# A change to a kernel

A Trainium2 kernel in Tile. Each change is traced through the code before it is run; then its result is given, and at the end why.

## The inputs

From the reference program:

~~~python
D_MODEL = 1024
BATCH = 1
SEQ = 256
DEPTH = 1
CHUNK = 64
N_MEM = 256
A_HEADS = 8
A_HEAD_DIM = 64
A_WIDTH = A_HEADS * A_HEAD_DIM
DECAY_LORA = 64
AAA_LORA = 64
GATE_LORA = 128
LNX_EPS = 64e-5
B_BLOCKS = 8
B_WIDTH = 512
B_BLOCK_DIM = B_WIDTH // B_BLOCKS
B_CONV = 4
LRU_C = 8.0
X_HEADS = 4
X_HEAD_DIM = D_MODEL // X_HEADS
D_FF = 2816
FFN_CONV = 3
NORM_EPS = 1e-6
RWKV_COLS = 3 * A_WIDTH + DECAY_LORA + AAA_LORA + GATE_LORA
P_IN = RWKV_COLS + 2 * B_WIDTH + 2 * D_MODEL
DEPTH_2 = 2
Q_BLOCK = 128
EPS = 1e-6
NEG_INF = -1e30
ROPE_THETA = 500000.0
RET_THETA = 10000.0
RET_HEADS = 4
RET_DK = 64
RET_DV = 128
MLA_HEADS = 8
MLA_Q_RANK = 256
MLA_KV_RANK = 128
MLA_NOPE = 64
MLA_ROPE = 32
MLA_DV = 64
DIFF_HEADS = 4
DIFF_HD = 64
DIFF_ROT = DIFF_HD // 4
N_BRANCH = 3
BRANCH_WIDTH = 512
CROSS_HEADS = 4
CROSS_HD = D_MODEL // CROSS_HEADS
IN_WIDTH = sum(IN_SPLITS)
_drawn_inputs = setup_inputs
def setup_inputs(seed=0):
    out = dict(first_inputs(seed))
    for name, value in second_inputs(seed + 1).items():
        if name != "x":
            out[name + "_2"] = value
    return out
def setup_inputs(seed=0):
    import zlib
    import numpy as np
    out = dict(_drawn_inputs(seed))
    spreads = {}
    factors = {'k_k': 7.45,
     'lnx_b': 3.18,
     'b_rg_a': 8.0,
     'b_rg_x': 8.0,
     'norm_x_g': 5.622,
     'norm_mem_g': 3.348,
     'ffn_conv_b': 2.949,
     'mla_q_norm_2': 8.0,
     'mla_kv_norm_2': 4.313,
     'diff_lambda_2': 5.016}
    for name, (base, spread) in spreads.items():
        noise = np.random.default_rng([zlib.crc32(name.encode()), seed]).standard_normal(out[name].shape)
        drawn = base * np.exp(spread * noise) if base else spread * noise
        out[name] = __import__('jax').numpy.asarray(drawn.astype(out[name].dtype))
    for name, factor in factors.items():
        out[name] = (out[name] * factor).astype(out[name].dtype)
    return out
~~~

## The kernel

This version passes the check below. Parts that the changes do not touch are left out, as marked.

~~~python
import math
from contextlib import ExitStack
import concourse.bass as bass
import concourse.tile as tile
from concourse import mybir
from concourse._compat import with_exitstack
F32 = mybir.dt.float32
F32R = mybir.dt.float32r
I32 = mybir.dt.int32
AF = mybir.ActivationFunctionType
ALU = mybir.AluOpType
AX = mybir.AxisListType
PSUM = bass.MemoryType.PSUM
D = 1024
KD = 8
T = 256
# ... lines 17 to 22 stand in the diff
LNX_EPS = 64e-5
NEG = -1e30
VEC = [
    ("b_in", 38), ("mu_shift", 14), ("w0", 4), ("a0", 4), ("k_k", 4), ("k_a", 4), ("r_k", 4),
    ("lnx_g", 4), ("lnx_b", 4), ("conv_b_w", 16), ("conv_b_b", 4), ("b_rg_a", 4), ("b_rg_x", 4),
    ("lru_lambda", 4), ("ffn_conv_w", 66), ("ffn_conv_b", 22),
]
VOFF, _o = {}, 0
for _n, _c in VEC:
    VOFF[_n] = _o
    _o += _c
NVEC = _o
TWO_PI, _r = [], 2 * math.pi
for _i in range(3):
    _e = math.floor(math.log2(_r)) - 7
    _p = math.floor(_r / 2.0 ** _e) * 2.0 ** _e
    TWO_PI.append(_p)
    _r -= _p
TWO_PI.append(_r)
# ... lines 42 to 77 left out
class Core:
# ... lines 79 to 88 left out
    def bank(self, tag="p"):
        return self.ps.tile([128, 512], F32, tag=tag, name="b" + tag, bufs=2)
    def wide(self, i):
        return self.ps.tile([128, 1024], F32, tag="a%d" % i, name="a%d" % i, bufs=1)
    def s4(self, shape, dtype=F32, name="s4"):
        return self.sl4.tile(shape, dtype, tag="s4", name=name)
# ... lines 95 to 98 left out
    def pool(self, name, bufs=1, side=None):
        self.uid += 1
        kw = {} if side is None else {"side": side}
        return self.tc.tile_pool(name="%s%d" % (name, self.uid), bufs=bufs, reuse_waits="tile", **kw)
    def mkR(self, pool):
        def R(name, shape, dtype=F32, bufs=None):
            return pool.tile(shape, dtype, tag=name, name=name, bufs=bufs)
        return R
    def phase(self, pool):
        self.R = self.mkR(pool)
        return self.R
    def merge(self, tiles):
        out = []
        for jj, m in enumerate(tiles):
# ... lines 113 to 119 stand in the diff
        for n in names:
# ... lines 121 to 126 stand in the diff
            self.nc.sync.dma_start(out=t, in_=self.a["cst"][:, o:o + c])
            self.cst[n] = t
    def setup(self):
        nc = self.nc
        self.x0 = self.load_x(self.a["x"][0])
        self.load_const(["ident"])
# ... lines 133 to 135 left out
    def split(self, src, h, l):
        first = self.nc.scalar.copy(out=h, in_=src)
        self.nc.vector.tensor_tensor(out=l, in0=src, in1=h.bitcast(F32), op=ALU.subtract)
        return first.ins
    def weights(self, src, a, b, new=None):
        raw = self.wp.tile([128, a, b], F32, tag="raw", name="raw")
        self.nc.sync.dma_start(out=raw, in_=src)
        new = new or self.mkR(self.wp)
        w = Pair(new("wh", [128, a, b], F32R), new("wl", [128, a, b], F32R))
        self.split(raw, w.h, w.l)
        return w
    def wcols(self, src, c0, n, nk=KD):
        v = src.rearrange("(k p) n -> p k n", p=128)
        step = min(nk, 1024 // n)
        out = []
        for k in range(0, nk, step):
            s = min(step, nk - k)
            w = self.weights(v[:, k:k + s, c0:c0 + n], s, n)
            out += [w[:, i, :] for i in range(s)]
        return out
    def mm3(self, out, a, b, start, stop):
        mm = self.nc.tensor.matmul
        mm(out, a.h, b.h, start=start, stop=False, skip_group_check=True)
        mm(out, a.h, b.l, start=False, stop=False, skip_group_check=True)
        mm(out, a.l, b.h, start=False, stop=stop, skip_group_check=True)
    def mm(self, out, a, b, start=True, stop=True):
        self.nc.tensor.matmul(out, a, b, start=start, stop=stop, skip_group_check=True)
    def fm_pair(self, b, name, bufs):
        p = Pair(self.R(name + "h", [128, 2, T], F32R, bufs), self.R(name + "l", [128, 2, T], F32R, bufs))
        self.split(b.rearrange("p (a c) -> p a c", a=2), p.h, p.l)
        return [p[:, 0, :], p[:, 1, :]]
    def proj_fm(self, w, xt, c0=0, n=2, tag="p"):
        b = self.bank(tag)
# ... lines 169 to 184 left out
        for half in range(2):
# ... lines 186 to 213 left out
    def rstd(self, ss, scale, eps, n=1, post=None):
# ... lines 215 to 225 left out
    def rms(self, x, junk, post=1.0, g=None):
        nc = self.nc
        ss = self.small(2, "ss")
        ag = None if g is None else self.s4([128, D], F32, "ag")
# ... lines 230 to 242 left out
    def normed(self, x, g):
        xn = self.s4([128, D], F32, "xn")
        r, _ = self.rms(x, xn)
# ... lines 246 to 250 left out
    def norm_T(self, xs, gsrc, dst=None):
        nc = self.nc
        g = self.gvec(gsrc)
        xt = dst
        for t in range(2):
            xn = self.normed(xs[t], g)
            if xt is None:
                xt = [Pair(self.s4([128, 4, T], F32R, "xth"), self.s4([128, 4, T], F32R, "xtl")) for _ in range(2)]
            for half in range(2):
                b = self.bank("c")
                for j in range(4):
                    k = half * 4 + j
                    nc.tensor.transpose(b[:, j * 128:(j + 1) * 128], xn[:, k * 128:(k + 1) * 128], self.ident)
                d = xt[half][:, :, t * 128:(t + 1) * 128]
                self.last_copy = self.split(b.rearrange("p (k c) -> p k c", k=4), d.h, d.l)
        return [xt[k // 4][:, k % 4, :] for k in range(KD)]
    def residual(self, xs, acc, gsrc=None, scale=1.0):
        nc = self.nc
# ... lines 269 to 275 stand in the diff
                    nc.vector.tensor_tensor(out=x[:, s], in0=acc[t][:, s], in1=xs[t][:, s], op=ALU.add)
            else:
                r, ag = self.rms(acc[t], x, scale, g)
                for h in range(2):
                    s = slice(h * 512, h * 512 + 512)
                    nc.vector.scalar_tensor_tensor(out=x[:, s], in0=ag[:, s], scalar=r, in1=xs[t][:, s],
                                                   op0=ALU.mult, op1=ALU.add)
            out.append(x)
        return out
    def load_x(self, src):
        xs = []
        for t in range(2):
            x = self.s4([128, D], F32, "x")
            self.nc.sync.dma_start(out=x, in_=src[t * 128:(t + 1) * 128, :])
            xs.append(x)
        return xs
    def ffn(self, xs, gsrc, w_in, w_out, hidden, fill=None):
        xt = self.norm_T(xs, gsrc)
# ... lines 294 to 311 left out
    def swiglu_hidden(self, j, bg, bu):
        nc = self.nc
        sg = self.R("sg", [128, 512])
# ... lines 315 to 318 left out
    def vec(self, name, i):
        o = VOFF[name] + i
        return self.vecs[:, o:o + 1]
    def conv_hidden(self, j, bg, bu):
# ... lines 323 to 325 left out
        for i in range(2):
# ... lines 327 to 329 left out
            nc.scalar.activation(out=c[:, i, :], in_=g, func=AF.Identity, scale=w[2],
                                 bias=self.vec("ffn_conv_b", f))
# ... lines 332 to 339 left out
    def mem_T(self, mem, gsrc, R):
        dst = [Pair(R("mth%d" % i, [128, 4, T], F32R), R("mtl%d" % i, [128, 4, T], F32R)) for i in range(2)]
        return self.norm_T(self.load_x(mem), gsrc, dst)
# ... lines 343 to 352 left out
    def softmax_bank(self, v, n, scale, p):
# ... lines 354 to 356 left out
        nm = self.small(n, "nm")
# ... lines 358 to 365 left out
    def cross(self, xs, gx, w_q, w_o, mt, w_kv, raw=(), mid=None):
        nc = self.nc
        R = self.R
        xt = self.norm_T(xs, gx)
        after = self.last_copy
# ... lines 371 to 393 left out
        def values(h):
# ... lines 395 to 401 left out
            b = self.bank("c")
# ... lines 403 to 407 left out
        for i in range(len(raw), 8):
            get(i)
        for h in range(4 + LAG):
            if h < 4:
                for i in (h, 4 + h):
                    if i < len(raw):
# ... lines 414 to 416 left out
                values(h - LAG)
        if mid:
            mid()
        return self.down_all([outs[h][i] for h in range(4) for i in range(2)], w_o)
# ... lines 421 to 432 stand in the diff
        nc.vector.tensor_scalar(out=out[:, :, 0:1], in0=pb[:, :, 0:1], scalar1=-1.0, scalar2=None, op0=ALU.mult)
        for i in range(2):
            nc.vector.scalar_tensor_tensor(out=out[:, i, :], in0=out[:, i, :], scalar=self.vec("mu_shift", f0 + i),
# ... lines 436 to 450 stand in the diff
        kf, rf = F("kf"), F("rf")
        vf = self.R("i3_%d" % hf, [128, 2, 2, T])[:, 0]
# ... lines 453 to 462 stand in the diff
        I = lambda k: self.R("i%d_%d" % (k, hf), [128, 8, 128])
        I2 = lambda k: self.R("i%d_%d" % (k, hf), [128, 2, 2, T])
        W = lambda: self.wide(hf)
        v8 = lambda b: b.rearrange("p (u c) -> p u c", u=8)
        two = lambda b: b.rearrange("p (i c) -> p i c", i=2)
        flat = lambda t: t.rearrange("p i c -> p (i c)")
        js = [2 * hf, 2 * hf + 1]
        units = [(e, p, j) for e in range(2) for p in range(2) for j in range(2)]
# ... lines 471 to 490 stand in the diff
        for i, j in enumerate(js):
            V.tensor_scalar(out=kk[:, i, :], in0=kf[:, i, :], scalar1=vec("k_k", j), scalar2=None, op0=ALU.mult)
        V.tensor_tensor(out=t, in0=kk, in1=kk, op=ALU.mult)
        b = W()
        for i in range(2):
            mm(b[:, i * T:(i + 1) * T], cst["bd"], t[:, i, :])
        V.tensor_scalar(out=m, in0=two(b[:, 0:512]), scalar1=1e-24, scalar2=None, op0=ALU.max)
        S.activation(out=y, in_=m, func=AF.Ln)
        S.activation(out=y, in_=y, func=AF.Exp, scale=-0.5)
        V.tensor_tensor(out=t, in0=y, in1=y, op=ALU.mult)
        V.scalar_tensor_tensor(out=t, in0=t, scalar=-0.5, in1=m, op0=ALU.mult, op1=ALU.mult)
        V.scalar_tensor_tensor(out=y, in0=t, scalar=1.5, in1=y, op0=ALU.add, op1=ALU.mult)
        V.tensor_tensor(out=kk, in0=kk, in1=y, op=ALU.mult)
        ep, en = m, y
        for i in range(2):
            V.tensor_tensor_scan(out=cl[:, i, :], data0=cst["reset"], data1=lw[:, i, :], initial=0.0,
                                 op0=ALU.mult, op1=ALU.add)
        V.tensor_tensor(out=lw, in0=cl, in1=lw, op=ALU.subtract)
        S.activation(out=lw, in_=lw, func=AF.Exp)
        S.activation(out=ep, in_=cl, func=AF.Exp)
        S.activation(out=en, in_=cl, func=AF.Exp, scale=-1.0)
        ar = Rh("ar", [128, 2, 2, 2, 128])
        for p in range(2):
            V.scalar_tensor_tensor(out=ar[:, :, p, 0, :], in0=kk[:, :, tok(p)], scalar=-1.0, in1=lw[:, :, tok(p)],
                                   op0=ALU.mult, op1=ALU.mult)
# ... lines 516 to 526 stand in the diff
        for i, j in enumerate(js):
            V.scalar_tensor_tensor(out=bon[:, i, :], in0=rf[:, i, :], scalar=vec("r_k", j), in1=kf[:, i, :],
                                   op0=ALU.mult, op1=ALU.mult)
        V.tensor_tensor(out=kf, in0=kf, in1=en, op=ALU.mult)
        b = W()
        for i in range(2):
            mm(b[:, i * T:(i + 1) * T], cst["bd"], bon[:, i, :])
        V.tensor_tensor(out=bon, in0=two(b[:, 0:512]), in1=vf, op=ALU.mult)
        anv = Rh("anv", [128, 2, 4, 2, 64])
        tmb = Rh("tmb", [128, 2, 2, 128])
        tmk = Rh("tmk", [128, 2, 2, 128])
        tmv = Rh("tmv", [128, 2, 2, 128])
        for group in (((lambda p: ar[:, :, p, 0, :]), None), ((lambda p: bf[:, :, tok(p)]), tmb)), \
                (((lambda p: kf[:, :, tok(p)]), tmk), ((lambda p: vf[:, :, tok(p)]), tmv)):
            b = W()
            for q, (src, dst) in enumerate(group):
# ... lines 543 to 563 left out
        mt, n = I(0), I(4)
# ... lines 565 to 570 left out
        V.tensor_tensor(out=x, in0=v8(b), in1=lv8(0), op=ALU.mult)
        V.tensor_tensor(out=x, in0=x, in1=idb, op=ALU.add)
# ... lines 573 to 577 left out
        S.copy(out=anv[:, :, :, 1, :].rearrange("p e q c -> p (e q) c"),
               in_=b[:, 0:512].rearrange("p (u c) -> p u c", u=8))
        for lv in range(2, 7):
# ... lines 581 to 596 left out
            else:
                for u in range(8):
                    mm(b[:, uc(u)], y[:, u, :], xt_[:, u, :])
                V.tensor_tensor(out=xt_, in0=v8(b), in1=xt_, op=ALU.add)
        xx = self.R("i1_%d" % hf, [128, 2, 4, 2, 64])
        b = W()
        for u in range(8):
            mm(b[:, uc(u)], xt_[:, u, :], anv_u(u).rearrange("p a c -> p (a c)"))
        for k in range(2):
            S.copy(out=xx[:, k].rearrange("p q e c -> p e q c"),
                   in_=b.rearrange("p (e q a c) -> p e q a c", e=2, q=4, a=2)[:, :, :, k, :])
        rb, rk = I(0), I(4)
        inner(bf, 1, rb)
        inner(kf, 1, rk)
        qp = self.R("i3_%d" % hf, [128, 4, 2, 128])
        b = W()
        for u, (e, p, j) in enumerate(units):
            q = p * 2 + j
            mm(b[rows(e), uc(q)], xx[:, 0, q, e, :], rb[:, u, :])
        V.tensor_tensor(out=qp[:, 0:2], in0=b[:, 0:512].rearrange("p (a j c) -> p a j c", a=2, j=2),
                        in1=ar[:, :, :, 1, :].rearrange("p j a c -> p a j c"), op=ALU.add)
        bdb = cst["bd"].unsqueeze(1).to_broadcast([128, 2, 128])
        idb2 = self.ident.unsqueeze(1).to_broadcast([128, 2, 128])
        pair = lambda r, k, p, j: xx[r, k, p * 2 + j, :, :].rearrange("p e c -> p (e c)")
        st = self.R("anv%d" % hf, [128, 3, 2, 128])
        b = W()
        for q, (p, r) in enumerate(((0, rows(1)), (1, rows(0)))):
            for j in range(2):
                mm(b[:, q * 512 + j * 128:q * 512 + j * 128 + 128], pair(r, 0, p, j), tmb[r, p, j, :])
# ... lines 626 to 656 stand in the diff
        yc = self.R("i2_%d" % hf, [128, 2, 8, 64])
        yc, ys = yc[:, 0], yc[:, 1]
        V.tensor_tensor(out=yc, in0=bv, in1=mu.unsqueeze(2).to_broadcast([128, 8, 64]), op=ALU.subtract)
        S.activation(out=ys, in_=yc, func=AF.Square)
        va = self.small(8, "gva")
        V.tensor_reduce(out=va, in_=ys, axis=AX.X, op=ALU.add)
        rs = self.rstd(va, 1.0 / 64, LNX_EPS, 8)
        V.tensor_tensor(out=yc, in0=yc, in1=rs.unsqueeze(2).to_broadcast([128, 8, 64]), op=ALU.mult)
        b = W()
        for q in range(4):
            nc.tensor.transpose(b[:, uc(q)], yc[:, 2 * q:2 * q + 2, :].rearrange("p h c -> p (h c)"), self.ident)
        z = self.R("i0_%d" % hf, [128, 2, T])
        for i, j in enumerate(js):
            S.activation(out=z[:, i, :].rearrange("p (a c) -> p a c", a=2),
                         in_=b[:, 0:512].rearrange("p (a j c) -> p a j c", a=2, j=2)[:, :, i, :],
                         func=AF.Identity, scale=vec("lnx_g", j), bias=vec("lnx_b", j))
        V.tensor_tensor(out=z, in0=z, in1=bon, op=ALU.add)
        V.tensor_tensor(out=z, in0=z, in1=gf, op=ALU.mult)
# ... lines 675 to 681 stand in the diff
                for i in range(2):
                    self.biased(dst[:, j + i, :], b, i, f0 + j + i, func)
        return px, gy, Pair(self.s4([128, 4, T], F32R, "lhh"), self.s4([128, 4, T], F32R, "lhl"))
    def rglru_consts(self):
        nc, a = self.nc, self.a
        V, S = nc.vector, nc.scalar
        wg = self.s4([128, 2, 4, 128], F32, "wrg")
        nc.gpsimd.memset(wg, 0.0)
        wg = [wg[:, 0], wg[:, 1]]
        for nm, g in zip(("w_rg_a", "w_rg_x"), wg):
            for e in range(2):
                nc.sync.dma_start(out=g[e * 64:(e + 1) * 64, :, e * 64:(e + 1) * 64],
                                  in_=a[nm][0, e::2].rearrange("j i o -> i j o"))
        o = VOFF["lru_lambda"]
        lam = self.vecs[:, o:o + 4]
        e, s, s2, q, ls = [self.keep(4, "ls%d" % i) for i in range(5)]
        V.scalar_tensor_tensor(out=e, in0=lam, scalar=-1.0, in1=lam, op0=ALU.mult, op1=ALU.min)
        S.activation(out=e, in_=e, func=AF.Exp)
        V.tensor_scalar(out=s, in0=e, scalar1=2.0, scalar2=None, op0=ALU.add)
        V.reciprocal(out=s, in_=s)
        V.tensor_tensor(out=s, in0=s, in1=e, op=ALU.mult)
        V.tensor_tensor(out=s2, in0=s, in1=s, op=ALU.mult)
        V.tensor_scalar(out=q, in0=s2, scalar1=2.0 / 17, scalar2=2.0 / 15, op0=ALU.mult, op1=ALU.add)
        for n in (13, 11, 9, 7, 5, 3, 1):
            V.tensor_tensor(out=q, in0=q, in1=s2, op=ALU.mult)
            V.tensor_scalar(out=q, in0=q, scalar1=2.0 / n, scalar2=None, op0=ALU.add)
        V.tensor_tensor(out=q, in0=q, in1=s, op=ALU.mult)
# ... lines 709 to 716 stand in the diff
        V, S = nc.vector, nc.scalar
# ... lines 718 to 740 stand in the diff
            S.activation(out=th, in_=th, func=AF.Exp, scale=-0.5)
            V.tensor_tensor(out=ga, in0=th, in1=th, op=ALU.mult)
# ... lines 743 to 757 stand in the diff
        Rg = self.phase(gate_pool)
        with self.pool("m1") as pool:
            self.phase(pool)
            lora = self.lora(xt)
            krv = [self.rwkv_proj(xt, 0)]
# ... lines 763 to 789 stand in the diff
        return self.residual(self.load_x(a["x"][0]), acc)
    def kv_job(self, mt, w_kv, raw):
        todo = list(enumerate(raw))
        def fill(n):
            for _ in range(min(n, len(todo))):
                i, r = todo.pop(0)
                b = self.kv_chunk(mt, w_kv, i)
                self.nc.scalar.copy(out=r.rearrange("p i c -> p (i c)"), in_=b)
        return fill
    def run(self, out):
        a, nc = self.a, self.nc
        n2 = a["cross_norms_2"]
        side = ExitStack()
        mem = {}
# ... lines 804 to 810 stand in the diff
            mem.update(mt=mt, raw=raw, fill=self.kv_job(mt, a["cross_wkv_2"][l], raw))
        fill = lambda n: mem["fill"](n)
        def start_ffn():
            fill(2)
# ... lines 815 to 825 stand in the diff
        xs = self.final_norm(self.residual(xs, acc), a["norm_final_g"])
        with self.pool("b2") as pool:
            self.load_const(["ret"], pool)
            for l in range(2):
                acc = self.ffn(xs, a["ffn1_norms_2"][l, 0], a["ffn1_w13_2"][l], a["ffn1_w2_2"][l], self.swiglu_hidden,
                               lambda: fill(3))
                xs = self.residual(xs, acc, a["ffn1_norms_2"][l, 1], 0.5)
                acc = self.mix2(l, xs, lambda: fill(6))
                xs = self.residual(xs, acc, a["mix_norms_2"][l, 1])
                with self.pool("cr") as cp:
                    self.phase(cp)
                    acc = self.cross(xs, n2[l, 0], a["cross_wq_2"][l], a["cross_wo_2"][l], mem["mt"],
                                     a["cross_wkv_2"][l], mem["raw"], mid=(lambda: prepare(1)) if l == 0 else None)
                xs = self.residual(xs, acc, n2[l, 1])
                acc = self.ffn(xs, a["ffn2_norms_2"][l, 0], a["ffn2_w13_2"][l], a["ffn2_w2_2"][l], self.swiglu_hidden,
                               (lambda: fill(2)) if l == 0 else None)
                xs = self.residual(xs, acc, a["ffn2_norms_2"][l, 1], 0.5)
        for t in range(2):
            nc.sync.dma_start(out=out[t * 128:(t + 1) * 128, :], in_=xs[t])
        side.close()
    def rope_tables(self):
        nc = self.nc
        V, S = nc.vector, nc.scalar
# ... lines 849 to 852 left out
        V.tensor_copy(out=pf, in_=pos)
# ... lines 854 to 875 left out
        V.tensor_scalar(out=ns, in0=out[1], scalar1=-1.0, scalar2=None, op0=ALU.mult)
        self.cos, self.sin, self.nsin = out[0], out[1], ns
    def rope(self, out, x, n, hw, t, o):
        V = self.nc.vector
# ... lines 880 to 884 left out
        one = [128, n, hw]
        V.tensor_tensor(out=tb[:, :, 0, :], in0=xv[:, :, 1, :], in1=tab(self.nsin).unsqueeze(1).to_broadcast(one), op=ALU.mult)
        V.tensor_tensor(out=tb[:, :, 1, :], in0=xv[:, :, 0, :], in1=tab(self.sin).unsqueeze(1).to_broadcast(one), op=ALU.mult)
        V.tensor_tensor(out=ov, in0=xv, in1=tab(self.cos).unsqueeze(1).unsqueeze(1).to_broadcast(sh), op=ALU.mult)
        V.tensor_tensor(out=ov, in0=ov, in1=tb, op=ALU.add)
# ... lines 890 to 903 left out
    def head_norm(self, b, post):
        nc = self.nc
        o = self.R("pd", [128, 8, 128], bufs=2)
        v = b.rearrange("p (h c) -> p h c", h=8)
        nc.scalar.activation(out=o, in_=v, func=AF.Square)
        ss = self.small(8, "hn")
        nc.vector.tensor_reduce(out=ss, in_=o, axis=AX.X, op=ALU.add)
        r = self.rstd(ss, 1.0 / 128, EPS, 8, post)
        nc.vector.tensor_tensor(out=o, in0=v, in1=r.unsqueeze(2).to_broadcast([128, 8, 128]), op=ALU.mult)
        return o
# ... lines 914 to 918 left out
    def mla_low(self, l, xt):
        nc, a, R = self.nc, self.a, self.R
        V, S = nc.vector, nc.scalar
# ... lines 922 to 924 left out
        bs = self.proj_tm(self.wcols(a["w_in_2"][l], 1536, 416), xt, 416)
        mt = Pair(self.s4([128, 3, T], F32R, "mlh"), self.s4([128, 3, T], F32R, "mll"))
        kr = R("kr", [128, 2, 32])
        for t in range(2):
# ... lines 929 to 938 left out
            b2 = self.bank("c")
# ... lines 940 to 943 left out
    def mla_half(self, l, low, hf):
        a, R = self.a, self.R
        V, S = self.nc.vector, self.nc.scalar
# ... lines 947 to 949 left out
        for q, (nm, w, lo, hi) in enumerate((("mla_wq_b_2", 384, 0, 2), ("mla_wkv_b_2", 512, 2, 3))):
            bs = self.proj_tm(self.wcols(a[nm][l], hf * w, w, hi - lo), m[lo:hi], w)
# ... lines 952 to 967 left out
        V, S, R = self.nc.vector, self.nc.scalar, self.R
# ... lines 969 to 990 left out
    def diff_lam(self, l):
        nc, R = self.nc, self.R
        V, S = nc.vector, nc.scalar
        lp = R("dlp", [128, 4, 64])
        nc.sync.dma_start(out=lp.rearrange("p a c -> p (a c)"),
                          in_=self.a["diff_lambda_2"][l].rearrange("a c -> (a c)").partition_broadcast(128))
        V.tensor_tensor(out=lp[:, 0:2, :], in0=lp[:, 0::2, :], in1=lp[:, 1::2, :], op=ALU.mult)
        le = self.small(2, "le")
        V.tensor_reduce(out=le, in_=lp[:, 0:2, :], axis=AX.X, op=ALU.add)
        S.activation(out=le, in_=le, func=AF.Exp)
        nlam = R("nlam", [128, 1])
        V.tensor_tensor(out=nlam, in0=le[:, 1:2], in1=le[:, 0:1], op=ALU.subtract)
        V.tensor_scalar(out=nlam, in0=nlam, scalar1=-self.lam_init(l), scalar2=None, op0=ALU.add)
# ... lines 1004 to 1007 left out
        S = self.nc.scalar
# ... lines 1009 to 1022 left out
    def tokens(self, src, c0, xt):
        vt = self.s4([128, 2, 512], F32, "vt")
        bs = self.proj_tm(self.wcols(src, c0, 512), xt, 512)
# ... lines 1026 to 1028 left out
    def diff_att(self, l, ft, vt, nlam, bp):
        V, S, R = self.nc.vector, self.nc.scalar, self.R
        pts = {}
        first = None
        for t, w, heads in ((0, 128, [0, 1, 2, 3]), (1, 256, [0, 1]), (1, 256, [2, 3])):
# ... lines 1034 to 1040 left out
            p, rc = self.masked_softmax(v, R("pd", [128, 8, 128], bufs=2).rearrange("p a c -> p (a c)").rearrange(
# ... lines 1042 to 1044 left out
            V.tensor_tensor(out=p[:, 0:n, :], in0=p[:, 0:n, :], in1=p[:, n:, :], op=ALU.add)
# ... lines 1046 to 1048 left out
            b = self.wide(0)
            pt = R("pt", [128, 2, 384], bufs=3)
            for i, h in enumerate(heads):
                self.transposes(b[:, i * 512:i * 512 + 384], [first[:, h, :], p[:, i, 0:128], p[:, i, 128:256]])
                pts[h] = pt[:, i, :]
            S.copy(out=pt, in_=b.rearrange("p (i c) -> p i c", i=2)[:, :, 0:384])
        b = self.wide(0)
        self.pv_tokens(b, pts, vt)
        self.to_branch(bp, self.head_norm(b, 1.0 - self.lam_init(l)), 0)
    def ret_gate(self, l, xt):
        nc = self.nc
# ... lines 1060 to 1067 stand in the diff
        pts = {}
        dec = self.cst["ret"].rearrange("p (h c) -> p h c", h=4)
        for q in range(2):
            b = self.wide(1)
            for e in range(2):
                r = slice(e * 64, e * 64 + 64)
                qf, kf = ft[r, q, :], ft[r, 2 + q, :]
                self.mm(b[:, e * 512:e * 512 + T], kf[:, 0:128], qf)
                self.mm(b[:, e * 512 + T:e * 512 + 384], kf[:, 128:T], qf[:, 128:T])
            pt = R("pt", [128, 2, 384], bufs=3)
            V.tensor_tensor(out=pt, in0=b.rearrange("p (e c) -> p e c", e=2)[:, :, 0:384],
                            in1=dec[:, 2 * q:2 * q + 2, :], op=ALU.mult)
            for e in range(2):
# ... lines 1081 to 1087 stand in the diff
        nc, a = self.nc, self.a
        xt = self.norm_T(xs, a["mix_norms_2"][l, 0])
        fill()
        w_in = a["w_in_2"][l]
        with self.pool("m2") as pool:
# ... lines 1093 to 1097 left out
            for q in range(2):
                bs = self.proj_tm(self.wcols(w_in, 1952 + q * 512, 512), xt, 512)
                self.rotated(bs, dft[:, q * 4:q * 4 + 4, :], 8, 8, 48, 0)
# ... lines 1101 to 1104 left out
            rft = self.s4([128, 4, T], F32, "rft")
            self.rotated(self.proj_tm(self.wcols(w_in, 0, 512), xt, 512), rft, 8, 32, 0, 1)
            heads = self.mla_half(l, low, 1)
            self.mla_att(heads, bps[1][:, 2:4, :])
            rv = self.tokens(w_in, 512, xt)
            sg = self.ret_gate(l, xt)
            order = (2, 1, 0)
            gates = {}
# ... lines 1113 to 1125 stand in the diff
            for jj in range(4):
                gate(order[0], jj)
            for jj in range(4):
                branch(order[0], jj)
            with self.tc.high_priority(offset=self.tc.cur_priority - start):
                self.ret_att(rft, rv, sg, bps[0])
            for n in order[1:]:
                for jj in range(4):
                    gate(n, jj)
                    branch(n, jj)
            merged = self.merge([gates[order[0], jj] for jj in range(4)])
# ... lines 1137 to 1142 left out
_INS = [
    'x', 'mem', 'norm_mix_g', 'w_in', 'w_lora_up', 'a_lora_up', 'g_lora_up', 'w_branch_a', 'w_rg_a', 'w_rg_x',
# ... lines 1145 to 1149 left out
def kernel(**inputs):
# ... lines 1151 to 1157 left out
    vecs = [_np.asarray(inputs[n])[0].reshape(c, 128).T for n, c in VEC]
# ... lines 1159 to 1171 left out
~~~

## The check

Each version is built for the chip and then run in the instruction-level simulator with its race detector on. The run must end, and the outputs must be finite and agree with the reference within bounds. A version can fail by a data race, a semaphore race, a deadlock, NaN or inf, wrong values, a read of memory that it has not written, or a refusal by the build. The simulator fills memory that was never written with NaN and refuses most reads of bytes that still belong to an earlier tile. Tile gives a tile its slot at its first write; tiles of one tag take their slots in the order in which the code first writes them, while other ready work may be reordered; a deadlock over slots is found when the kernel is built.

## Change 1, to the kernel above

~~~diff
--- before.py
+++ after.py
@@ -17,6 +17,7 @@
 FF = 2816
 NJ = FF // 256
 LAG = 1
+NEARLY = 0
 TAIL = 3
 FTAIL = 3
 EPS = 1e-6
@@ -113,7 +114,9 @@
             if jj % 2 == 0:
                 p = Pair(self.s4([128, 4, T], F32R, "mh"), self.s4([128, 4, T], F32R, "ml"))
             o = p[:, (jj % 2) * 2:(jj % 2) * 2 + 2, :]
-            self.split(m, o.h, o.l)
+            self.nc.scalar.activation(out=o.h, in_=m, func=AF.Copy, scale=0.5)
+            self.nc.vector.scalar_tensor_tensor(out=o.l, in0=m, scalar=0.5, in1=o.h.bitcast(F32), op0=ALU.mult,
+                                                op1=ALU.subtract)
             out += [o[:, 0, :], o[:, 1, :]]
         return out
     def load_const(self, names, pool=None):
@@ -121,6 +124,8 @@
             if n == "vecs":
                 self.vecs = pool.tile([128, NVEC], F32, name="vecs")
                 self.nc.sync.dma_start(out=self.vecs, in_=self.a["vecs"])
+                self.hvecs = pool.tile([128, NVEC], F32, name="hvecs")
+                self.nc.vector.tensor_scalar(out=self.hvecs, in0=self.vecs, scalar1=0.5, scalar2=None, op0=ALU.mult)
                 continue
             o, c = COFF[n]
             t = (pool or self.const).tile([128, c], F32, name="c_" + n, tag="c_" + n)
@@ -269,7 +274,7 @@
         g = self.gvec(gsrc) if gsrc is not None else None
         out = []
         for t in range(2):
-            x = self.s4([128, D], F32, "x")
+            x = xs[t] if g is None else self.s4([128, D], F32, "x")
             if g is None:
                 for h in range(2):
                     s = slice(h * 512, h * 512 + 512)
@@ -421,12 +426,17 @@
     def final_norm(self, xs, gsrc):
         g = self.gvec(gsrc)
         return [self.normed(x, g) for x in xs]
+    def half(self, name, i):
+        o = VOFF[name] + i
+        return self.hvecs[:, o:o + 1]
     def biased(self, out, b, i, f, func=AF.Identity):
-        self.nc.scalar.activation(out=out, in_=b[:, i * T:(i + 1) * T], func=func, bias=self.vec("b_in", f))
+        h = func == AF.Tanh
+        self.nc.scalar.activation(out=out, in_=b[:, i * T:(i + 1) * T], func=func, scale=0.5 if h else 1.0,
+                                  bias=self.half("b_in", f) if h else self.vec("b_in", f))
     def shifted(self, xt, f0, out):
         nc = self.nc
         b = self.proj_fm(self.wcols(self.a["w_in"][0], f0 * 128, 256), xt)
-        pb = self.R("pb", [128, 2, T], bufs=2)
+        pb = self.R("pb", [128, 2, T], bufs=5)
         for i in range(2):
             self.biased(pb[:, i, :], b, i, f0 + i)
         nc.vector.tensor_tensor(out=out[:, :, 1:], in0=pb[:, :, :T - 1], in1=pb[:, :, 1:], op=ALU.subtract)
@@ -436,15 +446,16 @@
                                            in1=pb[:, i, :], op0=ALU.mult, op1=ALU.add)
     def lora(self, xt):
         nc, a, R = self.nc, self.a, self.R
-        lw_up = R("lwup", [128, 512])
+        lu = R("lu", [128, 2, 512])
+        lw_up, g_up = lu[:, 0], lu[:, 1]
         nc.sync.dma_start(out=lw_up[0:64], in_=a["w_lora_up"][0])
         nc.sync.dma_start(out=lw_up[64:128], in_=a["a_lora_up"][0])
-        g_up = R("gup", [128, 512])
         nc.sync.dma_start(out=g_up, in_=a["g_lora_up"][0])
         lp = R("lp", [128, 2, T])
         self.shifted(xt, 12, lp)
         nc.scalar.activation(out=lp[0:64, 0, :], in_=lp[0:64, 0, :], func=AF.Tanh)
-        nc.scalar.activation(out=lp[:, 1, :], in_=lp[:, 1, :], func=AF.Sigmoid)
+        nc.scalar.activation(out=lp[:, 1, :], in_=lp[:, 1, :], func=AF.Tanh, scale=0.5)
+        nc.vector.tensor_scalar(out=lp[:, 1, :], in0=lp[:, 1, :], scalar1=0.5, scalar2=0.5, op0=ALU.mult, op1=ALU.add)
         return lw_up, g_up, lp
     def rwkv_proj(self, xt, hf):
         F = lambda n: self.R("%s%d" % (n, hf), [128, 2, T])
@@ -453,10 +464,29 @@
         for dst, f0 in ((kf, 4), (rf, 0), (vf, 8)):
             self.shifted(xt, f0 + 2 * hf, dst)
         return kf, rf, vf
-    def rwkv(self, lora, krv, hf, zp):
+    def lora_up(self, lora, hf):
+        S, vec, mm = self.nc.scalar, self.vec, self.mm
+        lw_up, g_up, lp = lora
+        js = [2 * hf, 2 * hf + 1]
+        uc = lambda u: slice(u * 128, (u + 1) * 128)
+        W = lambda: self.wide(hf)
+        lwag = self.R("i0_%d" % hf, [128, 2, 2, T])
+        lw, ag, gf = lwag[:, 0], lwag[:, 1], self.R("gf%d" % hf, [128, 2, T])
+        b = W()
+        for q, (dst, r0, nm) in enumerate(((lw, 0, "w0"), (ag, 64, "a0"))):
+            for i, j in enumerate(js):
+                mm(b[:, q * 512 + i * T:q * 512 + (i + 1) * T], lw_up[r0:r0 + 64, uc(j)], lp[r0:r0 + 64, 0, :])
+            for i, j in enumerate(js):
+                S.activation(out=dst[:, i, :], in_=b[:, q * 512 + i * T:q * 512 + (i + 1) * T], func=AF.Tanh,
+                             scale=0.5, bias=self.half(nm, j))
+        b = W()
+        for i, j in enumerate(js):
+            mm(b[:, i * T:(i + 1) * T], g_up[:, uc(j)], lp[:, 1, :])
+        S.copy(out=gf.rearrange("p i c -> p (i c)"), in_=b[:, 0:512])
+        return lw, ag, gf
+    def rwkv(self, lup, krv, hf, zp):
         nc, cst, vec, mm = self.nc, self.cst, self.vec, self.mm
         V, G, S = nc.vector, nc.gpsimd, nc.scalar
-        lw_up, g_up, lp = lora
         kf, rf, vf = krv
         Rh = lambda n, shape: self.R("%s%d" % (n, hf), shape)
         F = lambda n: Rh(n, [128, 2, T])
@@ -471,20 +501,8 @@
         uc = lambda u: slice(u * 128, (u + 1) * 128)
         rows = lambda e: slice(e * 64, e * 64 + 64)
         tok = lambda p: slice(p * 128, p * 128 + 128)
-        lwag = I2(0)
-        lw, ag, gf = lwag[:, 0], lwag[:, 1], F("gf")
-        b = W()
-        for q, (dst, r0, nm) in enumerate(((lw, 0, "w0"), (ag, 64, "a0"))):
-            for i, j in enumerate(js):
-                mm(b[:, q * 512 + i * T:q * 512 + (i + 1) * T], lw_up[r0:r0 + 64, uc(j)], lp[r0:r0 + 64, 0, :])
-            for i, j in enumerate(js):
-                S.activation(out=dst[:, i, :], in_=b[:, q * 512 + i * T:q * 512 + (i + 1) * T], func=AF.Sigmoid,
-                             bias=vec(nm, j))
-        b = W()
-        for i, j in enumerate(js):
-            mm(b[:, i * T:(i + 1) * T], g_up[:, uc(j)], lp[:, 1, :])
-        S.copy(out=flat(gf), in_=b[:, 0:512])
-        V.tensor_scalar(out=lw, in0=lw, scalar1=-0.6065306597126334, scalar2=None, op0=ALU.mult)
+        lw, ag, gf = lup
+        V.tensor_scalar(out=lw, in0=lw, scalar1=1.0, scalar2=-0.5 * 0.6065306597126334, op0=ALU.add, op1=ALU.mult)
         kk = F("kk")
         t01, t2c = I2(1), I2(2)
         t, m, y, cl = t01[:, 0], t01[:, 1], t2c[:, 0], t2c[:, 1]
@@ -516,11 +534,11 @@
             V.tensor_tensor(out=ar[:, :, p, 1, :], in0=rf[:, :, tok(p)], in1=ep[:, :, tok(p)], op=ALU.mult)
         wend = self.keep(8, "wend%d" % hf)
         V.tensor_copy(out=wend.rearrange("p (j c) -> p j c", j=2), in_=ep[:, :, 63::64])
-        V.tensor_tensor(out=kk, in0=kk, in1=ag, op=ALU.mult)
-        V.tensor_tensor(out=kk, in0=kk, in1=en, op=ALU.mult)
+        V.scalar_tensor_tensor(out=kk, in0=ag, scalar=1.0, in1=kk, op0=ALU.add, op1=ALU.mult)
+        V.scalar_tensor_tensor(out=kk, in0=kk, scalar=0.5, in1=en, op0=ALU.mult, op1=ALU.mult)
         bf = kk
         for i, j in enumerate(js):
-            V.tensor_scalar(out=ag[:, i, :], in0=ag[:, i, :], scalar1=-1.0, scalar2=vec("k_a", j),
+            V.tensor_scalar(out=ag[:, i, :], in0=ag[:, i, :], scalar1=-1.0, scalar2=self.half("k_a", j),
                             op0=ALU.add, op1=ALU.mult)
         V.scalar_tensor_tensor(out=kf, in0=ag, scalar=1.0, in1=kf, op0=ALU.add, op1=ALU.mult)
         bon = rf
@@ -626,31 +644,32 @@
         for q in range(2):
             V.tensor_tensor(out=qp[:, 2 + q], in0=two(b[:, q * 512:q * 512 + 256]), in1=bdb, op=ALU.mult)
             V.tensor_tensor(out=qp[:, 2 + q], in0=qp[:, 2 + q], in1=idb2, op=ALU.add)
+        b, b2 = W(), self.bank("c")
+        sts = [b[:, 0:256], b[:, 256:512], b2[:, 0:256]]
+        bo = b[:, 512:1024]
+        o = lambda c, j: sts[c][:, j * 128:(j + 1) * 128]
         for c in range(3):
             p, r = c // 2, rows(c % 2)
-            b = W()
-            o = lambda j: b[:, j * 128:(j + 1) * 128]
             for j in range(2):
-                mm(o(j), tmb[r, p, j, :], pair(r, 1, p, j), j == 0, False)
-                mm(o(j), tmk[r, p, j, :], tmv[r, p, j, :], False, c == 0 and j == 1)
+                mm(o(c, j), tmb[r, p, j, :], pair(r, 1, p, j), c != 1 and j == 0, False)
+                mm(o(c, j), tmk[r, p, j, :], tmv[r, p, j, :], False, c == 0)
+        for u, (e, p, j) in enumerate(units):
+            h = p * 4 + 2 * j + e
+            oh = bo[:, h * 64:(h + 1) * 64]
+            mm(oh, rb[:, u, :], xx[:, 1, p * 2 + j, e, :], u == 0, False)
+            mm(oh, rk[:, u, :], tmv[:, p, j, rows(e)], False, False)
+        for c in range(3):
             if c:
                 for j in range(2):
-                    mm(o(j), qp[:, 1 + c, j, :], st[:, c - 1, j, :], False, j == 1)
+                    mm(o(c, j), qp[:, 1 + c, j, :], st[:, c - 1, j, :], False, True)
             for j in range(2):
-                V.scalar_tensor_tensor(out=st[:, c, j, :], in0=o(j), scalar=wend[:, j * 4 + c:j * 4 + c + 1],
+                V.scalar_tensor_tensor(out=st[:, c, j, :], in0=o(c, j), scalar=wend[:, j * 4 + c:j * 4 + c + 1],
                                        in1=cst["bd"], op0=ALU.mult, op1=ALU.mult)
-        b = W()
-        for u, (e, p, j) in enumerate(units):
-            h = p * 4 + 2 * j + e
-            o = b[:, h * 64:(h + 1) * 64]
-            mm(o, rb[:, u, :], xx[:, 1, p * 2 + j, e, :], u == 0, False)
-            mm(o, rk[:, u, :], tmv[:, p, j, rows(e)], False, False)
-        for c in range(1, 4):
-            p, r = c // 2, rows(c % 2)
+            p, r = (c + 1) // 2, rows((c + 1) % 2)
             for j in range(2):
-                o = (p * 2 + j) * 128
-                mm(b[r, o:o + 128], qp[:, p, j, r], st[:, c - 1, j, :], False, c == 3 and j == 1)
-        bv = b[:, 0:512].rearrange("p (h c) -> p h c", h=8)
+                q = (p * 2 + j) * 128
+                mm(bo[r, q:q + 128], qp[:, p, j, r], st[:, c, j, :], False, c == 2 and j == 1)
+        bv = bo.rearrange("p (h c) -> p h c", h=8)
         mu = self.small(8, "gmu")
         V.tensor_reduce(out=mu, in_=bv, axis=AX.X, op=ALU.add)
         V.tensor_scalar(out=mu, in0=mu, scalar1=1.0 / 64, scalar2=None, op0=ALU.mult)
@@ -675,7 +694,7 @@
         self.split(z, zp.h, zp.l)
     def rglru_proj(self, xt):
         px = self.s4([128, 4, T], F32, "px")
-        gy = self.R("gy", [128, 4, T])
+        gy = self.R("lu", [128, 4, T])
         for dst, f0, func in ((px, 14, AF.Identity), (gy, 18, AF.Gelu_apprx_tanh)):
             for j in (0, 2):
                 b = self.proj_fm(self.wcols(self.a["w_in"][0], (f0 + j) * 128, 256), xt)
@@ -709,8 +728,8 @@
         V.tensor_scalar(out=ls, in0=lam, scalar1=0.0, scalar2=None, op0=ALU.min)
         V.tensor_tensor(out=ls, in0=ls, in1=q, op=ALU.subtract)
         ls8 = self.keep(8, "ls8")
-        V.tensor_scalar(out=ls8[:, 0:4], in0=ls, scalar1=8.0, scalar2=None, op0=ALU.mult)
-        V.tensor_scalar(out=ls8[:, 4:8], in0=ls, scalar1=16.0, scalar2=None, op0=ALU.mult)
+        V.tensor_scalar(out=ls8[:, 0:4], in0=ls, scalar1=4.0, scalar2=None, op0=ALU.mult)
+        V.tensor_scalar(out=ls8[:, 4:8], in0=ls, scalar1=8.0, scalar2=None, op0=ALU.mult)
         return wg, ls8
     def rglru(self, consts, proj):
         nc, vec, mm = self.nc, self.vec, self.mm
@@ -718,23 +737,28 @@
         wg, ls8 = consts
         pxs, gy, hp = proj
         out = []
-        F = lambda n: self.R("l" + n, [128, T])
-        for j in range(4):
-            xb, ga, gx, ex, e2 = F("xb"), F("ga"), F("gx"), F("ex"), F("e2")
-            px = pxs[:, j, :]
-            cw = [vec("conv_b_w", q_ * 4 + j) for q_ in range(4)]
-            S.activation(out=xb, in_=px, func=AF.Identity, scale=cw[3], bias=vec("conv_b_b", j))
-            for d in (1, 2, 3):
-                V.scalar_tensor_tensor(out=xb[:, d:], in0=px[:, :T - d], scalar=cw[3 - d],
-                                       in1=xb[:, d:], op0=ALU.mult, op1=ALU.add)
-            b = self.bank("c")
-            for q, (w, dst, nm) in enumerate(((wg[0], ga, "b_rg_a"), (wg[1], gx, "b_rg_x"))):
-                mm(b[:, q * T:(q + 1) * T], w[:, j, :], xb)
-                S.activation(out=dst, in_=b[:, q * T:(q + 1) * T], func=AF.Sigmoid, bias=vec(nm, j))
+        z1, z2 = [lambda j, o=o: ls8[:, o + j:o + j + 1] for o in (0, 4)]
+        for j0 in (0, 2):
+            xb, ga, gx, ex, e2 = [self.R("pb", [128, 2, T], bufs=5) for _ in range(5)]
+            px = pxs[:, j0:j0 + 2, :]
+            ba, bx = self.bank("c"), self.bank("c")
+            for i in range(2):
+                j = j0 + i
+                cw = [vec("conv_b_w", q_ * 4 + j) for q_ in range(4)]
+                S.activation(out=xb[:, i, :], in_=px[:, i, :], func=AF.Identity, scale=cw[3], bias=vec("conv_b_b", j))
+                for d in (1, 2, 3):
+                    V.scalar_tensor_tensor(out=xb[:, i, d:], in0=px[:, i, :T - d], scalar=cw[3 - d],
+                                           in1=xb[:, i, d:], op0=ALU.mult, op1=ALU.add)
+            for w, bk, dst, nm in ((wg[0], ba, ga, "b_rg_a"), (wg[1], bx, gx, "b_rg_x")):
+                for i in range(2):
+                    mm(bk[:, i * T:(i + 1) * T], w[:, j0 + i, :], xb[:, i, :], i == 0, i == 1)
+                for i in range(2):
+                    S.activation(out=dst[:, i, :], in_=bk[:, i * T:(i + 1) * T], func=AF.Tanh, scale=0.5,
+                                 bias=self.half(nm, j0 + i))
             th = px
-            S.activation(out=ex, in_=ga, func=AF.Exp, scale=ls8[:, j:j + 1])
-            S.activation(out=e2, in_=ga, func=AF.Exp, scale=ls8[:, 4 + j:5 + j])
-            S.activation(out=th, in_=ga, func=AF.Tanh, scale=ls8[:, j:j + 1])
+            for dst, f, z in ((ex, AF.Exp, z1), (e2, AF.Exp, z2), (th, AF.Tanh, z1)):
+                for i in range(2):
+                    S.activation(out=dst[:, i, :], in_=ga[:, i, :], func=f, scale=z(j0 + i), bias=z(j0 + i))
             V.scalar_tensor_tensor(out=e2, in0=e2, scalar=1.0, in1=th, op0=ALU.add, op1=ALU.mult)
             V.tensor_scalar(out=e2, in0=e2, scalar1=-1.0, scalar2=1e-30, op0=ALU.mult, op1=ALU.max)
             S.activation(out=th, in_=e2, func=AF.Ln)
@@ -743,15 +767,18 @@
             V.scalar_tensor_tensor(out=ga, in0=ga, scalar=-0.5, in1=e2, op0=ALU.mult, op1=ALU.mult)
             V.scalar_tensor_tensor(out=th, in0=ga, scalar=1.5, in1=th, op0=ALU.add, op1=ALU.mult)
             V.tensor_tensor(out=e2, in0=e2, in1=th, op=ALU.mult)
-            V.memset(e2[:, 0:1], 1.0)
-            V.tensor_tensor(out=xb, in0=xb, in1=gx, op=ALU.mult)
-            V.tensor_tensor(out=xb, in0=xb, in1=e2, op=ALU.mult)
-            V.tensor_tensor_scan(out=ga, data0=ex, data1=xb, initial=0.0, op0=ALU.mult, op1=ALU.add)
-            V.tensor_tensor(out=ga, in0=ga, in1=gy[:, j, :], op=ALU.mult)
-            self.split(ga, hp.h[:, j, :], hp.l[:, j, :])
-            out.append(hp[:, j, :])
+            V.memset(e2[:, :, 0:1], 1.0)
+            V.scalar_tensor_tensor(out=xb, in0=gx, scalar=1.0, in1=xb, op0=ALU.add, op1=ALU.mult)
+            V.scalar_tensor_tensor(out=xb, in0=xb, scalar=0.5, in1=e2, op0=ALU.mult, op1=ALU.mult)
+            for i in range(2):
+                V.tensor_tensor_scan(out=ga[:, i, :], data0=ex[:, i, :], data1=xb[:, i, :], initial=0.0,
+                                     op0=ALU.mult, op1=ALU.add)
+            V.tensor_tensor(out=ga, in0=ga, in1=gy[:, j0:j0 + 2, :], op=ALU.mult)
+            h = hp[:, j0:j0 + 2, :]
+            self.split(ga, h.h, h.l)
+            out += [h[:, 0, :], h[:, 1, :]]
         return out
-    def mix1(self, gate_pool, load, side):
+    def mix1(self, gate_pool, load, early, side):
         nc, a = self.nc, self.a
         xt = self.norm_T(self.x0, a["norm_mix_g"][0])
         load(["vecs"])
@@ -763,27 +790,30 @@
             load(["bd", "up", "lvl", "reset"])
             consts = self.rglru_consts()
             krv.append(self.rwkv_proj(xt, 1))
+            lup = [self.lora_up(lora, hf) for hf in range(2)]
             proj = self.rglru_proj(xt)
             zp = Pair(self.s4([128, 4, T], F32R, "zh"), self.s4([128, 4, T], F32R, "zl"))
             start = self.tc.cur_priority
             yb = self.rglru(consts, proj)
-            with self.tc.high_priority(offset=self.tc.cur_priority - start):
-                for hf in range(2):
-                    self.rwkv(lora, krv[hf], hf, zp[:, 2 * hf:2 * hf + 2, :])
-            ya = [zp[:, j, :] for j in range(4)]
             gates = []
             for jj in (4, 5, 6, 7, 0, 1, 2, 3):
                 b = self.proj_fm(self.wcols(a["w_in"][0], 2816 + jj * 256, 256), xt)
                 g = Rg("gate", [128, 2, T], bufs=8)
                 for i in range(2):
-                    self.biased(g[:, i, :], b, i, 22 + 2 * jj + i, AF.Sigmoid)
+                    self.biased(g[:, i, :], b, i, 22 + 2 * jj + i, AF.Tanh)
                 gates.append(g)
+            early()
+            with self.tc.high_priority(offset=self.tc.cur_priority - start):
+                for hf in range(2):
+                    self.rwkv(lup[hf], krv[hf], hf, zp[:, 2 * hf:2 * hf + 2, :])
+            ya = [zp[:, j, :] for j in range(4)]
         side()
         for y, nm, g0 in ((yb, "w_branch_b", 0), (ya, "w_branch_a", 4)):
             for jj in range(4):
                 b = self.proj_fm(self.wcols(a[nm][0], jj * 256, 256, 4), y)
                 g = gates[g0 + jj]
-                nc.vector.tensor_tensor(out=g, in0=b.rearrange("p (i c) -> p i c", i=2), in1=g, op=ALU.mult)
+                nc.vector.scalar_tensor_tensor(out=g, in0=g, scalar=1.0, in1=b.rearrange("p (i c) -> p i c", i=2),
+                                               op0=ALU.add, op1=ALU.mult)
                 if g0:
                     nc.vector.tensor_tensor(out=g, in0=g, in1=gates[jj], op=ALU.add)
         acc = self.down_all(self.merge(gates[4:8]), a["w_mix_out"][0])
@@ -804,7 +834,10 @@
         def open_side():
             self.rawp = side.enter_context(self.pool("raw", side="right"))
             mem["R"] = self.mkR(side.enter_context(self.pool("mt", side="right")))
-            mem["mt"] = self.mem_T(a["mem"][0], a["norm_mem_g"][0], mem["R"])
+        def early(pool):
+            mem["mt"] = self.norm_T(self.load_x(a["mem"][0]), a["norm_mem_g"][0])
+            mem["raw"] = [pool.tile([128, 2, T], F32, name="raw_b1%d" % i) for i in range(NEARLY)]
+            self.kv_job(mem["mt"], a["w_ckv"][0], mem["raw"])(8)
         def prepare(l):
             mt = self.mem_T(a["mem_2"][0], n2[l, 2], mem["R"])
             raw = [self.rawp.tile([128, 2, T], F32, tag="raw%d" % i, name="raw%d" % i) for i in range(6)]
@@ -815,11 +848,11 @@
             self.rope_tables()
         with self.pool("b1") as pool:
             with self.pool("gt") as gp:
-                xs = self.mix1(gp, lambda names: self.load_const(names, pool), open_side)
+                xs = self.mix1(gp, lambda names: self.load_const(names, pool), lambda: early(pool), open_side)
             with self.pool("cr") as cp:
                 self.phase(cp)
                 acc = self.cross(xs, a["norm_x_g"][0], a["w_cq"][0], a["w_co"][0], mem["mt"], a["w_ckv"][0],
-                                 mid=lambda: prepare(0))
+                                 mem["raw"], mid=lambda: prepare(0))
             xs = self.residual(xs, acc)
             acc = self.ffn(xs, a["norm_ffn_g"][0], a["w_ffn_in"][0], a["w_ffn_out"][0], self.conv_hidden,
                            start_ffn)
@@ -1060,8 +1093,9 @@
         sg = self.s4([128, 2, 512], F32, "sg")
         bs = self.proj_tm(self.wcols(self.a["w_in_2"][l], 1024, 512), xt, 512)
         for t in range(2):
-            nc.scalar.activation(out=sg[:, t, :], in_=bs[t], func=AF.Sigmoid)
-            nc.vector.tensor_tensor(out=sg[:, t, :], in0=bs[t], in1=sg[:, t, :], op=ALU.mult)
+            nc.scalar.activation(out=sg[:, t, :], in_=bs[t], func=AF.Tanh, scale=0.5)
+            nc.vector.scalar_tensor_tensor(out=sg[:, t, :], in0=sg[:, t, :], scalar=1.0, in1=bs[t],
+                                           op0=ALU.add, op1=ALU.mult)
         return sg
     def ret_att(self, ft, vt, sg, bp):
         V, R = self.nc.vector, self.R
@@ -1081,7 +1115,7 @@
                 pts[2 * q + e] = pt[:, e, :]
         b = self.wide(1)
         self.pv_tokens(b, pts, vt)
-        o = self.head_norm(b, None)
+        o = self.head_norm(b, 0.5)
         V.tensor_tensor(out=o, in0=o, in1=sg.rearrange("p t (h c) -> p (t h) c", h=4), op=ALU.mult)
         self.to_branch(bp, o, 1)
     def mix2(self, l, xs, fill):
@@ -1113,13 +1147,14 @@
             def gate(n, jj):
                 b = self.proj_fm(self.wcols(w_in, 3488 + n * D + jj * 256, 256), xt)
                 g = R("gm" if n == order[0] else "gate", [128, 2, T], bufs=4 if n == order[0] else 2)
-                nc.scalar.activation(out=g.rearrange("p i c -> p (i c)"), in_=b, func=AF.Sigmoid)
+                nc.scalar.activation(out=g.rearrange("p i c -> p (i c)"), in_=b, func=AF.Tanh, scale=0.5)
                 gates[n, jj] = g
             def branch(n, jj):
                 y = [bps[n][:, k, :] for k in range(4)]
                 b = self.proj_fm(self.wcols(a["w_branch_2"][l, n], jj * 256, 256, 4), y)
                 g, m = gates[n, jj], gates[order[0], jj]
-                nc.vector.tensor_tensor(out=g, in0=b.rearrange("p (i c) -> p i c", i=2), in1=g, op=ALU.mult)
+                nc.vector.scalar_tensor_tensor(out=g, in0=g, scalar=1.0, in1=b.rearrange("p (i c) -> p i c", i=2),
+                                               op0=ALU.add, op1=ALU.mult)
                 if n != order[0]:
                     nc.vector.tensor_tensor(out=m, in0=m, in1=g, op=ALU.add)
             start = self.tc.cur_priority
~~~

### Trace

1. Hunks in order.
- `NEARLY = 0`.
- `merge`: scaled Copy (0.5) into `o.h`, `scalar_tensor_tensor` into `o.l`.
- `load_const`: new tile `hvecs` = 0.5·`vecs`.
- `residual`: in-place into `xs[t]` when `g is None`.
- `half`, `biased`: Tanh path with scale 0.5 and halved bias.
- `shifted`: tag "pb" 2 → 5 slots.
- `lora`: "lwup" and "gup" join in tag "lu" [128,2,512]; sigmoid via Tanh.
- `lora_up`: split out of `rwkv`; tags "i0_hf", "gf", PSUM `wide(hf)`.
- `rwkv`: rescaled `lw`, `kk`, `ag`; state loop on one `W()` tile plus one `bank("c")`.
- `rglru_proj`: `gy` moves to tag "lu".
- `rglru_consts`: 8/16 → 4/8.
- `rglru`: pairs of j, five "pb" tiles, two "c" banks.
- `mix1`: gates and `early()` written before `rwkv`.
- `run`: `mem["mt"]` in tag "s4"; `raw` empty.
- `ret_gate`, `ret_att`, `gate`, `branch`: Tanh forms.

2. Algebra, with s = (1+t)/2 and t = tanh(x/2).
- `lw`: (t+1)·(−0.5·0.6065) matches.
- `kk`: (t+1)·kk·0.5·en matches.
- `ag`: (s−1)·k_a = (t−1)·k_a/2, which is `half("k_a", j)`.
- RG-LRU: s·8·ls = t·4ls + 4ls, which is `scale=z, bias=z` with the 4.0 and 8.0 factors. `xb` gets (gx+1) and then 0.5.
- Gates hold 2s·b, and `merge` halves the sum in both mixers.
- `ret_gate` gives twice the SiLU, and `head_norm(b, 0.5)` passes 0.5 to `rstd` as `post`; that body is left out, and `diff_att` uses the same argument as a multiplier.
- `biased` takes its Tanh path only for the gates, since `Gelu_apprx_tanh` is a different value.
The arithmetic closes.

3. First reads of new names. `hvecs` is written inside `load(["vecs"])`, the second statement after `nc, a = ...` in `mix1`, before every `half`. `lw_up` is covered by two DMAs (rows 0:64, 64:128), `g_up` by one. `gy` is first written in `rglru_proj`, whose code follows both `lora_up` calls, the only readers of `lu`. With one slot of 4 KiB, `gy` waits for those matmuls, and they need nothing later. `lwag` in "i0_hf" is released before `I(0)` as before. No unwritten read here.

4. Slots of "pb". `rglru` writes xb, ga, gx, ex, e2 in that order: five live tiles, five slots. Trip j0=2 takes slots that trip j0=0 frees with only its own work and `gy`. Earlier `shifted` tiles are already consumed. In `ba`, matmul i=0 starts and covers columns 0:256; i=1 has `start=False`, finds columns 256:512 with clear bits, and overwrites. The Trainium skill, "PSUM — Partial Sum Buffer", gives this as a working idiom: one start per bank and disjoint columns. Closed.

5. Written-bits in the new state loop. `wide` is [128,1024] fp32, two banks: columns 0:512 (bank A) and 512:1024 (`bo`, bank B).
- c=0: start at j=0 clears bank A and writes 0:128; j=1 overwrites 128:256; the `tmk` matmuls add.
- c=1: no start; columns 256:512 are clear, so they are overwritten and then added to.
- c=2: start at j=0 on `b2`.
- `bo`: u=0 starts bank B with 128 output partitions; h = p·4+2j+e runs over all 8 column blocks.
- Last loop: c=0 gives p=0, rows(1); c=1 gives p=1, rows(0); c=2 gives p=1, rows(1). These equal the old c=1..3 with `st[:, c-1]`.
No second start falls in an open group, so the sums are right if the writes land cleanly.

6. Row tiles in the same loop. The operands are sliced by `r = rows(c % 2)`: c=0 reads partitions 0:64, c=1 reads 64:128, c=2 reads 0:64. Each has K=64, so c=0 and c=1 are different row tiles of the array. Before the change, `b = W()` stood inside the loop; with `bufs=1`, each trip waited until the vector reads of the previous trip released the tile. That wait goes with the removed block. Now the four c=0 matmuls (columns 0:256) are followed at once on TensorE by the c=1 matmuls (columns 256:512). Both sets write bank A on all 128 partitions, hence the same quadrants.

7. Does anything order them? `mm(o(1, 0), tmb[r, p, j, :], pair(r, 1, p, j), ...)` reads only `tmb` and `xx`, which c=0 has already needed. The first vector read of `o(0, j)` is written after all three trips. So only queue order stands between `mm(o(0,1), tmk...)` on rows 0:64 and `mm(o(1,0), tmb...)` on rows 64:128. The Trainium skill, "TensorE: Matmul & The Clock Gate", states that matmuls start and end in program order, but that those on different row groups run concurrently, starting a few ns apart. The PSUM page adds that different row tiles may not access one bank at the same time, that software must separate them, and that such a pair raises the collision error. The passing code keeps such pairs apart: `lora_up` uses `q * 512` for rows 0 and 64, the `qp` loop uses `q * 512` for rows(1) and rows(0), and `ret_att` uses `e * 512`. The new c=0/c=1 pair shares a bank. This is a PSUM bank conflict, present for hf=0 and hf=1.

8. The pair c=1/c=2 is rows 64:128 into bank A and rows 0:64 into `b2`, a separate tile and bank, so it is clean. The `bo` matmuls and the `qp` matmuls contract over all 128 partitions. Vector reads of bank A against TensorE writes of bank A are two engines within one tile, which Tile serialises.

9. Slots of "s4" and "c". `early()` writes 2 "x", one "g", 2 "xn" and 4 `xt` tiles of tag "s4" after `zp` is declared but before `rwkv` first writes it. The four `mt` tiles stay live until `cross`, beside `hp` and `zp`. The slot count of `sl4` is in lines left out, so no sum can be formed; the in-place residual lowers the later demand by two tiles. `b2` takes "c" after the four `norm_T` banks in code order, and those do not depend on `rwkv`. No cycle follows from the printed lines.

10. Remaining places. With `NEARLY = 0`, `raw` is empty, `fill(8)` runs zero trips, and `cross` runs `range(0, 8)` as with `raw=()`. The in-place residual writes `xs[t][:, s]` from the same slice, after any `norm_T` that reads it, and Tile orders that. Each new vector instruction has at most one PSUM input (`b`, `bs[t]`, `o(c, j)`). "pb" grows by 6 KiB, while "lxb" to "le2" (5 KiB) and "gy" (4 KiB) go.

11. Weighing. The algebra, the written-bits and the printed slot counts hold. A build-time slot deadlock on "s4" would come earlier, but it rests on an unseen count. The fault of step 7 follows from printed lines on every schedule that issues the two trips back to back: two row tiles write bank A of `wide(hf)` with nothing but queue order between them. The forecast is a data race of the PSUM bank conflict kind, in the first `rwkv` state loop.

Verdict before the run: it fails with a data race (chance of passing: 17 in 100).

### Result

The version failed with a data race.

~~~text
PsumBankConflict: PSUM bank conflict (core 0): PE WRITE(a0_1954) and the earlier PE WRITE(a0_1954) both use PSUM bank 4, partitions 0-31, and nothing orders them: the earlier instruction is PE instruction #1137 and engine PE is only synchronized with PE instructions through #1126. PSUM collision: two Tensor Engine matmuls from different row tiles (stationary operands at SBUF partitions 0 and 64, tiling mode 64x128) write the same PSUM bank quadrant (partitions 0-127 and 0-127) without ordering. The PE array runs different row tiles of one tiling mode concurrently; on trn2 this is NRT error 1004 (PSUM_COLLISION) at 4 or more fp32 columns per matmul and silently wrong sums at 1-2 columns.
Prior Instruction I-1959 :  PE Matmult out=[dt.float32@a0_1954_set+128:[[1024, 128], [1, 128]]] in=[dt.float32@tmv0_1674_set+128:[[512, 64], [1, 128]], dt.float32@tmk0_1673_set+128:[[512, 64], [1, 128]]] start_tensor_calc=False stop_tensor_calc=True tile_size=(64, 128) tile_position=(0, 0) 
Current Instruction I-1960 :  PE Matmult out=[dt.float32@a0_1954_set+256:[[1024, 128], [1, 128]]] in=[dt.float32@i1_0_1899_set+66048:[[1024, 64], [1, 128]], dt.float32@tmb0_1672_set+32768:[[512, 64], [1, 128]]] start_tensor_calc=False stop_tensor_calc=False tile_size=(64, 128) tile_position=(64, 0) 
~~~

## Trying a fix

Step 7 found this. I-1959 is the c=0, j=1 `tmk` matmul (position (0, 0), column 128); I-1960 is c=1, j=0 (position (64, 0), column 256), both in bank 4. The repair gives c=1 `b2`, leaving bank A to c=0 and c=2.

~~~diff
--- before.py
+++ after.py
@@ -646,5 +646,5 @@
             V.tensor_tensor(out=qp[:, 2 + q], in0=qp[:, 2 + q], in1=idb2, op=ALU.add)
         b, b2 = W(), self.bank("c")
-        sts = [b[:, 0:256], b[:, 256:512], b2[:, 0:256]]
+        sts = [b[:, 0:256], b2[:, 0:256], b[:, 256:512]]
         bo = b[:, 512:1024]
         o = lambda c, j: sts[c][:, j * 128:(j + 1) * 128]
@@ -652,5 +652,5 @@
             p, r = c // 2, rows(c % 2)
             for j in range(2):
-                mm(o(c, j), tmb[r, p, j, :], pair(r, 1, p, j), c != 1 and j == 0, False)
+                mm(o(c, j), tmb[r, p, j, :], pair(r, 1, p, j), c != 2 and j == 0, False)
                 mm(o(c, j), tmk[r, p, j, :], tmv[r, p, j, :], False, c == 0)
         for u, (e, p, j) in enumerate(units):
~~~

Bank A now receives 64-row matmuls from rows 0:64 only, and rows 64:128 write `b2`. The start moves with the bank: c=1 clears `b2`, and c=2 finds columns 256:512 clear after c=0's start. No tile is added, so space stays the same. The build already passed the slot test. What remains is a second fault later in the run, such as values, hidden by the early stop; the traced algebra speaks against it. Chance of passing: 83 in 100.

The patched version passed the check.

The run confirms the cause: with c=1 moved to `b2` and the start moved along, the race is gone and the outputs agree with the reference (not run on a chip). This cures the fault. It adds no wait, keeps the hoisted tile and gives up no part of the change. The printed lines show no other place to mend.

## Why change 1 failed

The cause is the one that steps 6 and 7 give. At 128 columns per matmul the Trainium skill, "PSUM — Partial Sum Buffer", puts the outcome at error 1004, so a chip would meet the fault too (not run).

The trace in hindsight. Steps 6 and 7 decided the case and hold, save for one name in step 7: in the passing code the `q * 512` lines for rows 0 and 64 stand in `rwkv`, and `lora_up` comes only with the change. Step 9 left the slot count of `sl4` open; the version was built and run, so there is no build-time slot deadlock on "s4". Step 2 rested on the left-out body of `rstd` for `post`; the patched version's outputs agree with the reference, which bears that reading out. The conflict for hf=1, claimed in step 7, was never shown by a message, since the run stopped at hf=0; the patch covers both halves.

To carry over. When a change removes a wait between matmuls whose operands lie in different row tiles, as by hoisting a PSUM tile out of a loop, list bank, quadrant and row tile for each matmul. Different row tiles of one tiling mode that write one bank quadrant need a wait or an explicit drain between them, or else different banks; disjoint columns of the bank do not separate them.
